# A change to a kernel

A Trainium2 kernel in Tile for eight cores. Each change is traced through the code before it is run; then its result is given, and at the end why.

## The inputs

From the reference program:

~~~python
D_MODEL = 1024
BATCH = 1
SEQ = 256
DEPTH = 2
HEAD_DIM = 64
D_MIX = D_MODEL
DN_HEADS = 6
DN_WIDTH = DN_HEADS * HEAD_DIM
FX_HEADS = 6
FX_WIDTH = FX_HEADS * HEAD_DIM
POOL_GROUPS = 4
POOL_WIDTH = D_MIX - DN_WIDTH - FX_WIDTH
POOL_GROUP_DIM = POOL_WIDTH // POOL_GROUPS
POOL_WINDOWS = (2, 4, 8, 16)
CONV_WIDTH = 4
DN_CHUNK = 64
FX_BLOCK = 128
D_FF = 2816
N_EXPERTS = 8
TOP_K = 2
D_FF_EXPERT = 1536
N_DENSE = (DEPTH + 1) // 2
N_MOE = DEPTH // 2
EPS = 1e-6
N_IN = 4 * DN_WIDTH + 2 * DN_HEADS + 3 * FX_WIDTH + FX_HEADS + POOL_WIDTH
kernel_name = 'hybrid_deltanet_fox_pool_moe'
F32 = jnp.float32
_drawn_inputs = setup_float32
def setup_float32(seed: int = 0) -> dict:
    key = jax.random.key(0)
    ks = list(jax.random.split(key, 32))
    counter = [0]
    def nk():
        counter[0] += 1
        return ks[counter[0] - 1]
    def nrm(shape, scale):
        return scale * jax.random.normal(nk(), shape, F32)
    def gain(shape):
        return 1.0 + nrm(shape, 0.05)
    L = DEPTH
    x = nrm((BATCH, SEQ, D_MODEL), 1.0)
    norm1 = gain((L, D_MODEL))
    w_in = nrm((L, D_MODEL, N_IN), D_MODEL ** -0.5)
    dn_conv = nrm((L, CONV_WIDTH, 3 * DN_WIDTH), CONV_WIDTH ** -0.5)
    dn_a_log = jnp.log(jax.random.uniform(nk(), (L, DN_HEADS), F32, 1.0, 16.0))
    dt0 = jnp.exp(jax.random.uniform(nk(), (L, DN_HEADS), F32, math.log(1e-3), math.log(1e-1)))
    dn_dt_bias = dt0 + jnp.log(-jnp.expm1(-dt0))
    dn_onorm = gain((L, HEAD_DIM))
    fx_qnorm = gain((L, HEAD_DIM))
    fx_knorm = gain((L, HEAD_DIM))
    fx_f_bias = 2.0 + nrm((L, FX_HEADS), 0.5)
    pool_w = nrm((L, POOL_GROUPS, POOL_GROUP_DIM, POOL_GROUP_DIM), POOL_GROUP_DIM ** -0.5)
    pool_scale = 1.0 + nrm((L, POOL_WIDTH), 0.1)
    w_out = nrm((L, D_MIX, D_MODEL), 0.5 * D_MIX ** -0.5)
    norm2 = gain((L, D_MODEL))
    ffn_gate = nrm((N_DENSE, D_MODEL, D_FF), D_MODEL ** -0.5)
    ffn_up = nrm((N_DENSE, D_MODEL, D_FF), D_MODEL ** -0.5)
    ffn_down = nrm((N_DENSE, D_FF, D_MODEL), 0.5 * D_FF ** -0.5)
    router = nrm((N_MOE, D_MODEL, N_EXPERTS), D_MODEL ** -0.5)
    moe_gate = nrm((N_MOE, N_EXPERTS, D_MODEL, D_FF_EXPERT), D_MODEL ** -0.5)
    moe_up = nrm((N_MOE, N_EXPERTS, D_MODEL, D_FF_EXPERT), D_MODEL ** -0.5)
    moe_down = nrm((N_MOE, N_EXPERTS, D_FF_EXPERT, D_MODEL), 0.5 * D_FF_EXPERT ** -0.5)
    return {'x': x, 'norm1': norm1, 'w_in': w_in, 'dn_conv': dn_conv, 'dn_a_log': dn_a_log,
            'dn_dt_bias': dn_dt_bias, 'dn_onorm': dn_onorm, 'fx_qnorm': fx_qnorm, 'fx_knorm': fx_knorm,
            'fx_f_bias': fx_f_bias, 'pool_w': pool_w, 'pool_scale': pool_scale, 'w_out': w_out,
            'norm2': norm2, 'ffn_gate': ffn_gate, 'ffn_up': ffn_up, 'ffn_down': ffn_down,
            'router': router, 'moe_gate': moe_gate, 'moe_up': moe_up, 'moe_down': moe_down}
def setup_float32(seed=0):
    import zlib
    import numpy as np
    out = dict(_drawn_inputs(seed))
    spreads = {}
    factors = {'fx_qnorm': 3.781, 'fx_knorm': 3.669}
    for name, (base, spread) in spreads.items():
        noise = np.random.default_rng([zlib.crc32(name.encode()), seed]).standard_normal(out[name].shape)
        drawn = base * np.exp(spread * noise) if base else spread * noise
        out[name] = __import__('jax').numpy.asarray(drawn.astype(out[name].dtype))
    for name, factor in factors.items():
        out[name] = (out[name] * factor).astype(out[name].dtype)
    return out
def setup_inputs():
    return {k: jnp.asarray(v).astype(jnp.bfloat16) for k, v in setup_float32(0).items()}
~~~

## The kernel

This version passes the check below. Parts that the changes do not touch are left out, as marked.

~~~python
import contextlib
import concourse.bass as bass
from concourse import mybir
F32 = mybir.dt.float32
BF = mybir.dt.bfloat16
I32 = mybir.dt.int32
AF = mybir.ActivationFunctionType
OP = mybir.AluOpType
AX = mybir.AxisListType
ET = mybir.EngineType
GROUPS = [list(range(8))]
AX8 = ("core_a", "core_b", "hbm")
EPS = 1e-6
NEG = -1.0e30
CLAMP = 40.0
LNEXP = "natural_log_exp_and_others"
def input_shard_spec():
    return {
        "w_out": (None, None, AX8),
        "ffn_gate": (None, None, AX8),
        "ffn_up": (None, None, AX8),
        "ffn_down": (None, AX8, None),
        "router": (None, AX8, None),
        "moe_gate": (None, AX8, None, None),
        "moe_up": (None, AX8, None, None),
        "moe_down": (None, AX8, None, None),
    }
def kernel(tc, ins, outs):
    nc = tc.nc
    with (
        tc.sbuf_pool(name="const", bufs=1) as cp,
        tc.sbuf_pool(name="work", bufs=1) as wp,
        tc.psum_pool(name="psum", bufs=2) as pp,
        nc.allow_low_precision("bf16 operands with fp32 accumulation"),
    ):
        with tc.manual_schedule(engines={ET.PE, ET.Activation, ET.DVE, ET.Pool}):
            _body(tc, nc, ins, outs[0], cp, wp, pp)
def _body(tc, nc, ins, out, cp, wp, pp):
    V, A, G, PE, SP = nc.vector, nc.scalar, nc.gpsimd, nc.tensor, nc.sync
    mm = PE.matmul
    def ct(shape, dt, name):
        return cp.tile(shape, dt, name=name)
    def wt(shape, dt, name, bufs=1):
        return wp.tile(shape, dt, name=name, tag=name, bufs=bufs)
    def ps(tag, shape, dt=F32):
        return pp.tile(shape, dt, name="ps_" + tag, tag=tag, bufs=1 if tag in ("c0", "c1") else 2)
    def rng(v, lo, hi):
        return nc.s_assert_within(v, lo, hi, skip_runtime_bounds_check_because="function of the core index in range(8)")
    def off(eng):
        pid = eng.partition_id()
        is6 = rng(eng.snap((pid * 43) >> 8), 0, 1)
        is7 = rng(eng.snap((pid + 1) >> 3), 0, 1)
        h = rng(eng.snap(pid - is6 - is7), 0, 5)
        return pid, is6, is7, h
    def spin(n, rhs=None, tag="pj"):
        w = 512 if rhs is None else 256
        p = ps(tag, [128, 512])
        for i in range(n):
            mm(p[:, 0:w], lhsT=warm[:, 0:128], rhs=warm[:] if rhs is None else rhs,
               start=True, stop=True)
    D = slice(0, 64)
    H = slice(64, 128)
    warm = ct([128, 512], BF, "warm")
    V.memset(warm[:], 0.0)
    pidv, is6v, is7v, hv = off(V)
    stg0 = ct([8, 128], BF, "stg0")
    A.dma_start(out=stg0[:], in_=ins["norm1"][0].rearrange("(k p) -> k p", p=128))
    A.preload_act_table_set(LNEXP)
    xtok = cp.tile([128, 2, 1024], BF, name="xtok", tag="ag", bufs=3)
# ... lines 70 to 73 left out
    for l in range(2):
        W3.append(cp.tile([128, 8, 3, 128], BF, name=f"W3_{l}", tag=f"W3_{l}"))
# ... lines 76 to 78 left out
    def load_wab(l, e):
        e.dma_start(out=wab[:, l, :, 0:12], in_=wv[l][:, :, 1536:1548])
        e.dma_start(out=wab[:, l, :, 12:18], in_=wv[l][:, :, 2700:2706])
    load_wab(0, A)
    stga = ct([24, 384], BF, "stga")
    A.dma_start(out=stga[:], in_=ins["dn_conv"].rearrange("l t (b c) -> (l t b) c", b=3))
    pb3 = ct([70, 3, 12], BF, "pb3")
    def load_pb3():
      for j, nm in enumerate(("dn_dt_bias", "dn_a_log", "fx_f_bias")):
        SP.dma_start(out=pb3[64:70, j, :], in_=ins[nm].rearrange("l h -> (l h)").unsqueeze(0).to_broadcast([6, 12]))
    pid, is6, is7, h = off(SP)
    def load_w3(l, b):
        if b == 0:
            o1 = h * 64 + is6 * (2706 - 320) + is7 * 128
            o2 = h * 64 + 1548 + is6 * (2770 - 1868) + is7 * 128
        else:
            o1 = h * 64 + 384 * b
            o2 = h * 64 + 1548 + 384 * b
        SP.dma_start(out=W3[l][:, :, b, 0:64], in_=wv[l][:, :, bass.ds(rng(SP.snap(o1), 0, 2898), 64)])
        SP.dma_start(out=W3[l][:, :, b, 64:128], in_=wv[l][:, :, bass.ds(rng(SP.snap(o2), 0, 2898), 64)])
    def load_w4(l):
        SP.dma_start(out=W4[l][:, :, 0:64], in_=wv[l][:, :, bass.ds(h * 64 + 1152, 64)])
# ... lines 101 to 119 left out
    def load_wo(l):
        wo = ins["w_out"][l]
        SP.dma_start(out=Wo[l][0:64, 0:6, 0:128], in_=wo[0:384, :].rearrange("(k p) c -> p k c", p=64))
        SP.dma_start(out=Wo[l][64:128, 0:6, 0:128], in_=wo[384:768, :].rearrange("(k p) c -> p k c", p=64))
        SP.dma_start(out=Wo[l][:, 6:8, 0:128], in_=wo[768:1024, :].rearrange("(k p) c -> p k c", p=128))
# ... lines 125 to 145 left out
    def load_moe(k):
        SP.dma_start(out=Mg[:, k:k + 2, :], in_=mg[:, k:k + 2, :])
        SP.dma_start(out=Mu[:, k:k + 2, :], in_=mu[:, k:k + 2, :])
    def load_moe_mid():
        V.memset(Mg[0:1, 2:6:2, 0:1], 0.0)
        V.memset(Mu[0:1, 2:6:2, 0:1], 0.0)
        load_moe(2)
        load_moe(4)
    def load_moe_rest():
        V.memset(Mg[0:1, 0:8:6, 0:1], 0.0)
        V.memset(Mu[0:1, 0:8:6, 0:1], 0.0)
        V.memset(Md[0:1, 0:8:4, 0:1], 0.0)
        for k in (0, 6):
            load_moe(k)
        for k in (0, 4):
            SP.dma_start(out=Md[:, k:k + 4, :], in_=md[:, k:k + 4, :])
    def load_moe_last():
        V.memset(Md[0:1, 8, 0:1], 0.0)
        SP.dma_start(out=Md[:, 8:12, :], in_=md[:, 8:12, :])
    spin(5)
    io_i = ct([128, 128], F32, "io_i")
    G.iota(io_i[:], pattern=[[1, 128]], base=0, channel_multiplier=0, allow_small_or_imprecise_dtypes=True)
    io_p = ct([128, 1], I32, "io_p")
    G.iota(io_p[:], pattern=[[0, 1]], base=0, channel_multiplier=1)
    epst = ct([128, 1], F32, "epst")
    G.memset(epst[:], EPS)
    R = slice(64, 70)
    clampt = ct([128, 1], F32, "clampt")
    G.memset(clampt[:], CLAMP)
    e6 = ct([70, 6], F32, "e6")
    G.memset(e6[R, :], 1.0)
    G.affine_select(out=e6[R, :], in_=e6[R, :], pattern=[[-1, 6]], compare_op=OP.is_equal,
                    fill=0.0, base=0, channel_multiplier=1)
    keep = ct([70, 256], BF, "keep")
    G.memset(keep[R, :], 1.0)
    TLF = ct([128, 128], F32, "TLF")
# ... lines 182 to 201 left out
    G.memset(tab[64:128, 4, 7:8], 16.0)
    bd = ct([128, 128], BF, "bd")
    G.memset(bd[:], 0.0)
    G.memset(bd[0:64, 0:64], 1.0)
    G.memset(bd[64:128, 64:128], 1.0 / 64)
    pwb = ct([128, 2, 128], BF, "pwb")
    U = ct([128, 2, 128], BF, "U")
# ... lines 209 to 215 left out
    V.tensor_copy(io_pf[:], io_p[:])
    ident = ct([128, 128], BF, "ident")
    V.tensor_scalar(ident[:], io_i[:], io_pf[:], None, OP.is_equal)
    identf = ct([128, 128], F32, "identf")
    V.tensor_scalar(identf[:], io_i[:], io_pf[:], None, OP.is_equal)
    jb = ct([128, 8], I32, "jb")
    jf = ct([128, 8], F32, "jf")
    for i, sh in enumerate((1, 4)):
        V.tensor_scalar(jb[:, i:i + 1], io_p[:], sh, None, OP.arith_shift_right)
    V.tensor_copy(jf[:, 0:2], jb[:, 0:2])
    def rsqrt(o, i, scale=1.0, post=-0.5):
        A.activation(o, i, AF.Ln, bias=epst[0:o.shape[0], :], scale=scale)
        A.activation(o, o, AF.Exp, scale=post)
    xT0 = cp.tile([128, 8, 256], BF, name="xT0", tag="ag", bufs=3)
    lmask = ct([128, 3, 128], BF, "lmask")
    for i, b in enumerate((2, 16)):
        vi = wt([128, 128], F32, "vi", 2)
        G.iota(vi[:], pattern=[[1, 128 // b], [0, b]], base=0, channel_multiplier=0,
               allow_small_or_imprecise_dtypes=True)
        G.tensor_scalar(lmask[:, 2 - 2 * i, :], vi[:], jf[:, i:i + 1], None, OP.is_equal)
    gT = ct([128, 8], F32, "gT")
    pg0 = ps("pj", [128, 8], BF)
    PE.transpose(pg0[:], stg0[:], ident[0:8, 0:8])
    V.tensor_copy(gT[:], pg0[:])
    junk = cp.tile([128, 8, 128], BF, name="junk", tag="agh", bufs=4)
    ss0 = ct([128, 2], F32, "ss0")
    for b in range(2):
        A.activation(junk[:].rearrange("p a b -> p (a b)"), xtok[:, b, :], AF.Square, accum_out=ss0[:, b:b + 1])
    rsqrt(ss0[:], ss0[:], 1.0 / 1024)
    stgA = ct([24, 64], BF, "stgA")
    for q, tag in enumerate(("c0", "c1", "fx", "pj")):
        if q == 2:
            V.tensor_copy(stgA[:], stga[:, bass.ds(hv * 64, 64)])
        px = ps(tag, [128, 2, 256], BF)
        for b in range(2):
# ... lines 251 to 253 left out
        for k in range(2):
# ... lines 255 to 257 left out
            else:
                A.activation(xT0[:, kk, :], px[:, k, :], AF.Copy, scale=gT[:, kk:kk + 1])
    def w4_cols(l):
        for j, (c0, s0) in enumerate(((hv, 0), (hv + 6, 1), (hv + 12, 2))):
            V.tensor_copy(W4[l][:, :, 64 + s0:70:3], wab[:, l, :, bass.ds(c0, 1)].to_broadcast([128, 8, 2]))
    cdiag = ct([64, 24, 128], BF, "cdiag")
# ... lines 264 to 266 left out
    def conv_cols():
        p = ps("sx", [64, 24], BF)
        PE.transpose(p[:], stgA[:], ident[0:24, 0:24])
        return p
    def conv_diags(l):
        for b in (1, 0, 2):
            conv_diag(l, b)
    def conv_diag(l, b):
        r = b * 8 + l * 4
        t = l * 12 + b
        c0 = 64 if b == 2 else 0
        G.tensor_tensor(cdiag[:, r:r + 4, c0:c0 + 64], ident[0:64, 0:64].unsqueeze(1).to_broadcast([64, 4, 64]),
                        sA_[:, t:t + 10:3].unsqueeze(2).to_broadcast([64, 4, 64]), OP.mult)
    pcc = conv_cols()
    spin(2)
    dg = wt([128, 2, 128], F32, "dg")
    for b in range(2):
# ... lines 284 to 287 left out
    def ecol(i):
        return e6[R, i:i + 1]
    rc_ = ct([70, 18], F32, "rc_")
    def rcol(i):
        return rc_[R, i:i + 1]
    V.tensor_tensor(rcol(0), ecol(0), ecol(3), OP.add)
    V.tensor_tensor(rcol(1), ecol(1), ecol(4), OP.add)
    V.tensor_scalar(rcol(2), rcol(0), 2.0, -1.0, OP.mult, OP.add)
    V.tensor_scalar(rcol(3), rcol(1), -1.0, 1.0, OP.mult, OP.add)
    V.scalar_tensor_tensor(rcol(10), ecol(2), -1.0, ecol(5), OP.mult, OP.subtract)
    V.tensor_scalar(rcol(8), ecol(0), -1.0, None, OP.mult)
    V.tensor_copy(rcol(9), ecol(3))
    V.tensor_tensor(rcol(15), ecol(3), ecol(4), OP.add)
    V.tensor_scalar(bcol[R, :], ecol(4), -1.0, None, OP.mult)
    fb = ct([70, 1], F32, "fb")
    V.tensor_tensor(fb[R, :], ecol(5), ecol(4), OP.subtract)
    mP = ct([128, 128], BF, "mP")
    mF = ct([128, 128], BF, "mF")
    sel = ct([128, 5], F32, "sel")
    hsel = sel[:, 0:1]
    psel = ct([128, 1], F32, "psel")
    nhsel = ct([128, 1], F32, "nhsel")
    def scan_consts():
        V.tensor_scalar(mP[:], io_i[:], io_pf[:], NEG, OP.is_lt, OP.mult)
        V.tensor_scalar(keep[R, :], keep[R, :], rcol(3), None, OP.mult)
    def sel_consts():
        V.tensor_copy(sel[:], tab[:, :, bass.ds(pidv, 1)].rearrange("p a o -> p (a o)"))
    def attn_consts():
        V.tensor_scalar(psel[:], hsel, -1.0, 1.0, OP.mult, OP.add)
        V.tensor_scalar(nhsel[:], hsel, -0.5, None, OP.mult)
        V.tensor_scalar(mF[:], io_i[:], io_pf[:], NEG, OP.is_gt, OP.mult)
    def more_consts():
        V.tensor_scalar(TLF[R, :], TLF[R, :], ecol(5), None, OP.mult)
    pr0 = ps("fx", [128, 256])
    for b in range(2):
        mm(pr0[:, 128 * b:128 * b + 128], lhsT=onesr[:], rhs=dg[:, b, :], start=True, stop=True)
    r0 = wt([128, 256], F32, "r")
    A.copy(r0[:], pr0[:])
    def first_r():
        return r0
    win = sel[:, 4:5]
    ic16 = ct([128, 16], F32, "ic16")
    pt6 = ct([70, 6], F32, "pt6")
    ea = ct([70, 2], F32, "ea")
    def head_params():
        V.tensor_copy(pt6[R, :], pb3[R, :, :].rearrange("p j (l h) -> p (j l) h", l=2)[:, :, bass.ds(hv, 1)].rearrange("p a o -> p (a o)"))
        V.tensor_scalar(rc_[R, 4:6], pt6[R, 0:2], rcol(0), None, OP.mult)
        V.scalar_tensor_tensor(rc_[R, 4:6], pt6[R, 4:6], rcol(10), rc_[R, 4:6], OP.mult, OP.add)
        A.activation(ea[R, :], pt6[R, 2:4], AF.Exp)
    def counts():
        V.tensor_scalar(ic16[:], io_i[:, 0:16], 1.0, win, OP.add, OP.min)
        V.reciprocal(ic16[:], ic16[:])
    def rscales(l):
        G.tensor_scalar(rcol(11 + l), ea[R, l:l + 1], ecol(0), -1.0, OP.mult, OP.mult)
        G.tensor_scalar(rcol(6 + l), ea[R, l:l + 1], ecol(3), -1.0, OP.mult, OP.mult)
        G.tensor_tensor(rcol(6 + l), rcol(6 + l), fb[R, :], OP.add)
        G.tensor_tensor(rcol(16 + l), rcol(6 + l), rcol(15), OP.mult)
    def masks():
        G.tensor_tensor(lmask[:, 1, :], lmask[:, 0, :], lmask[:, 2, :], OP.subtract)
        same16 = wt([128, 128], BF, "same16")
        upper = wt([128, 128], BF, "upper")
        G.tensor_copy(same16[:], lmask[:, 0, :])
        G.tensor_tensor(lmask[:, 0, :], ident[:], lmask[:, 2, :], OP.subtract)
        G.tensor_scalar(upper[:], io_i[:], io_pf[:], None, OP.is_gt)
        G.tensor_tensor(lmask[:, 0, :], lmask[:, 0, :], upper[:], OP.mult)
        G.tensor_scalar(lmask[:, 2, :], same16[:], -1.0, 1.0, OP.mult, OP.add)
    sT = ct([128, 12], F32, "sT")
    pls_ = ct([128, 2], F32, "pls_")
    scol = ct([128, 2], F32, "scol")
    onq = ct([64, 2], F32, "onq")
    res0 = ct([128, 256], F32, "res0")
    def late_params():
        p = ps("sx", [128, 12], BF)
        PE.transpose(p[:], stag[0:12, :], ident[0:12, 0:12])
        A.copy(sT[:], p[:])
        G.tensor_scalar(sT[:, 0:2], sT[:, 0:2], 0.125, None, OP.mult)
        G.tensor_scalar(onq[:], sT[0:64, 4:6], hsel[0:64, :], None, OP.mult)
        G.tensor_scalar(pls_[:], sT[:, 6:8], psel[:], None, OP.mult)
        G.tensor_scalar(scol[:], pls_[:], hsel, None, OP.add)
        for part, c0 in ((D, 0), (H, 64)):
            G.tensor_tensor(pwb[part, :, c0:c0 + 64], pw0[part], psel[part, :].unsqueeze(2).to_broadcast([64, 2, 64]),
                            OP.mult)
    def residual():
        pidp = PE.partition_id()
        pr = ps("c0", [128, 256])
        for b in range(2):
            mm(pr[:, b * 128:(b + 1) * 128], lhsT=xtok[:, b, bass.ds(pidp * 128, 128)], rhs=ident[:],
               start=True, stop=True)
        A.copy(res0[:], pr[:])
# ... lines 377 to 379 left out
    RI = ct([128, 144], F32, "RI")
# ... lines 381 to 384 left out
    def moe_consts():
        G.tensor_scalar(io1[:], io_i[:], 1.0, None, OP.add)
        G.tensor_scalar(tri[:], io_i[:], io_pf[:], None, OP.is_ge)
        G.memset(onesb[:], 1.0)
        G.memset(RI[:, 136:144], 0.0)
        G.tensor_copy(RI[:, 0:128], identf[:])
        G.tensor_tensor(Wr, Wrb[:], sT[:, 11:12].to_broadcast([128, 8]), OP.mult)
        G.tensor_copy(Wr2[:, 0:8], Wr)
        G.tensor_tensor(Wr2[:, 8:16], Wr, Wr2[:, 0:8], OP.subtract)
    def transpose_wo():
        for q in range(2):
            p = ps("pj", [128, 4, 128], BF)
            for k in range(4):
                PE.transpose(p[:, k, :], Wo[1][:, 4 * q + k, 0:128], ident[:])
            (A.copy if q else V.tensor_copy)(WoT[:, 4 * q:4 * q + 4, :], p[:])
    def router_image():
        p = ps("sx", [128, 8, 16])
        for k in range(8):
            mm(p[:, k, :], lhsT=WoT[:, k, :], rhs=Wr2[:], start=True, stop=True)
        V.tensor_reduce(Mr[:], p[:].rearrange("p k (a e) -> p k e a", a=2), AX.X, OP.add)
        V.tensor_copy(Wo[1][:, :, 128:136], Mr[:])
        V.tensor_tensor(Wo[1][:, :, 136:144], Mr[:], Wo[1][:, :, 128:136], OP.subtract)
    def exchange(sends, name):
        with multi([d for d, *_ in sends]) as send:
            for d, src, kind, pat in sends:
                send(d, src, kind, pat)
# ... lines 411 to 414 left out
            def send(d, src, kind, pat):
                sem = sems.pop(0)
                inc = cc.remote_dma_broadcast_einops(d[:], src, remote_sem=sem, **{kind: pat})
                pend.append((sem, inc, d))
            def wait():
                for sem, inc, d in pend:
                    cc.wait_inc(sem, inc, acquire=[d[:]])
                pend.clear()
# ... lines 423 to 425 left out
    def agtile(name):
        return cp.tile([128, 8, 256], BF, name=name, tag="ag", bufs=3)
    def allgather(src, name):
        dst = agtile(name)
        exchange([(dst, src, "repeat", "R p f -> S p R f")], name)
        return dst
    th = [slice(0, 128), slice(128, 256)]
    def times_g(res, gcol):
        rg = wt([128, 256], F32, "rg")
        V.tensor_scalar(rg[:], res[:], gcol, None, OP.mult)
        return rg
    def share_x(parts_, res, rg, gcol, rname, name, side=None):
# ... lines 438 to 441 left out
        for b in range(2):
            q = parts_(b)
            V.scalar_tensor_tensor(xs[:, th[b]], q[:], gcol, rg[:, th[b]], OP.mult, OP.add)
            V.tensor_tensor(nres[:, th[b]], q[:], res[:, th[b]], OP.add)
            A.activation(sq[:, th[b]], nres[:, th[b]], AF.Square)
        mm(p[:], lhsT=ones16[:], rhs=sq[:], start=True, stop=True)
        ssr = wt([16, 256], BF, "ssr")
        V.tensor_copy(ssr[:], p[:])
        if side:
            side()
        spin(2 if side else 3)
        spin(8, xs[:])
        dst = agtile(name)
        ssa = wt([128, 256], BF, "ssa")
        exchange([(dst, xs[:], "repeat", "R p f -> S p R f"),
                  (ssa, ssr[:], "repeat", "R p f -> S (R p) f")], name)
        return nres, dst, ssa
    def row_rms(ssa):
        p = ps("fx", [128, 256])
        mm(p[:], lhsT=onesh[:], rhs=ssa[:], start=True, stop=True)
        r = wt([128, 256], F32, "r")
        rsqrt(r[:], p[:])
        return r
    JB = ((0, 256, 0), (256, 128, 128))
    def mixer(l, xT, rfun, side=None):
        pad = wt([128, 3, 260], BF, "pad")
        G.memset(pad[:, :, 0:4], 0.0)
        t4 = wt([70, 256], F32, "t4")
        rx = wt([70, 257], F32, "rx")
        G.memset(rx[R, 256:257], 0.0)
        ra = wt([70, 256], F32, "ra")
        sz = wt([64, 256], F32, "sz")
        gz = wt([64, 256], F32, "gz")
        qk = wt([128, 2, 256], BF, "qk")
        vT = wt([128, 256], BF, "vT")
        val = wt([70, 256], F32, "val")
        XR, XL, XLb = (xrow[:, i, :] for i in range(3))
        pj = {}
        def proj(b, tag):
            pj[b] = ps(tag, [128, 256])
            for k in range(8):
                mm(pj[b][:], lhsT=W3[l][:, k, b, :], rhs=xT[:, k, :], start=(k == 0), stop=(k == 7))
        def scaled(b):
            V.tensor_tensor(pad[:, b, 4:260], pj[b][:], r[:], OP.mult)
        pc = {}
        sk = wt([64, 256], F32, "sk")
        sq = wt([128, 256], F32, "sq")
        def conv(b, tag):
            m = 64 if b == 1 else 128
            pc[b] = pc[0] if b == 2 else ps(tag, [m, 256])
            for tau in range(4):
                mm(pc[b][:], lhsT=cdiag[:, b * 8 + l * 4 + tau, 0:m], rhs=pad[D, b, 1 + tau:257 + tau],
                   start=(tau == 0 and b < 2), stop=(tau == 3 and b > 0))
        def sig(t, i, src=None):
            A.activation(t, t if src is None else src, AF.Ln if i == 1 else AF.Exp, **(
                dict(bias=1.0) if i == 1 else dict(scale=-1.0)))
        def clamped(t, b):
            V.tensor_scalar(t, pc[b][:], -CLAMP, None, OP.max)
        if l:
            load_moe_rest()
        pj[1] = ps("pj", [128, 256])
        for k in range(8):
            if l and k == 2:
                r = rfun()
            mm(pj[1][:], lhsT=W3[l][:, k, 1, :], rhs=xT[:, k, :], start=(k == 0), stop=(k == 7))
        if l == 0:
            r = rfun()
        if l == 0:
            head_params()
        scaled(1)
        G.tensor_copy(qk[H, 1, :], pad[H, 1, 4:260])
        if l == 0:
            conv_diag(0, 0)
            rscales(0)
            conv_diag(0, 2)
            scan_consts()
        p4 = ps("pj", [70, 256])
        for k in range(8):
            mm(p4[:], lhsT=W4[l][:, k, :], rhs=xT[:, k, :], start=(k == 0), stop=(k == 7))
        V.tensor_tensor(t4[:], p4[:], r[0:70, :], OP.mult)
        G.tensor_scalar(sz[:], t4[D, :], -CLAMP, None, OP.max)
        ra_ops = [(lambda: A.activation(ra[R, :], t4[R, :], AF.Abs, scale=rcol(2), bias=rcol(4 + l))),
                  (lambda: A.activation(ra[R, :], ra[R, :], AF.Exp, scale=-1.0)),
                  (lambda: A.activation(ra[R, :], ra[R, :], AF.Ln, bias=1.0))]
        conv(1, "fx")
        if l == 0:
            sel_consts()
        clamped(sk[:], 1)
        V.tensor_scalar(rx[R, 0:256], t4[R, :], rcol(2), rcol(4 + l), OP.mult, OP.add)
        for i, f in enumerate(ra_ops):
            f()
            sig(sk[:], i)
        for i in range(3):
            sig(sz[:], i)
        proj(0, "c0")
        if l == 0:
            masks()
            attn_consts()
        scaled(0)
        if l == 0:
            more_consts()
        proj(2, "c1")
        conv(0, "sx")
        if l == 0:
            late_params()
        sqk = wt([128, 2, 256], BF, "sqk")
        rn = wt([128, 2, 256], F32, "rn")
        qn = wt([128, 2, 256], BF, "qn")
        V.scalar_tensor_tensor(rx[R, 0:256], rx[R, 0:256], 0.0, ra[R, :], OP.max, OP.add)
        V.tensor_tensor(qk[D, 1, :], sk[:], pc[1][:], OP.mult)
        V.tensor_tensor_scan(val[R, :], keep[R, :], rx[R, 0:256], 0.0, OP.mult, OP.add)
        V.tensor_tensor(sqk[:, 1, :], qk[:, 1, :], qk[:, 1, :], OP.mult)
        e1 = wt([128, 2], F32, "e1")
        px = ps("fx", [128, 4])
        for j in range(2):
            mm(px[:, j:j + 1], lhsT=rx[R, 1 + 128 * j:129 + 128 * j], rhs=rcol(16 + l), start=True, stop=True)
        spin(1, tag="c0")
        pn1 = ps("pj", [128, 256])
        mm(pn1[:], lhsT=bd[:], rhs=sqk[:, 1, :], start=True, stop=True)
        for j in range(2):
            mm(px[:, 2 + j:3 + j], lhsT=rx[R, 128 * j:128 * j + 128], rhs=bcol[R, :], start=True, stop=True)
        rsqrt(rn[:, 1, :], pn1[:])
        A.activation(e1[:], px[:, 0:2], AF.Exp)
        beta = wt([128, 2], F32, "beta")
        A.activation(beta[:], px[:, 2:4], AF.Exp)
        G.tensor_copy(qk[H, 0, :], pad[H, 0, 4:260])
        A.activation(XL[R, :], val[R, :], AF.Identity, scale=rcol(11 + l), bias=rcol(9))
        V.tensor_scalar(XR[R, :], val[R, :], rcol(6 + l), rcol(8), OP.mult, OP.add)
        V.tensor_scalar(XLb[R, :], val[R, :], rcol(11 + l), rcol(15), OP.mult, OP.add)
        scaled(2)
        if l == 0:
            counts()
        V.scalar_tensor_tensor(qn[:, 1, :], qk[:, 1, :], sT[:, 2 + l:3 + l], rn[:, 1, :], OP.mult, OP.mult)
        Z = 16
        xp = wt([128, Z + 256], F32, "xp")
        G.memset(xp[:, 0:Z], 0.0)
        G.tensor_copy(xp[:, Z:], pad[:, 0, 4:260])
        sA = wt([128, Z + 256], F32, "sA")
        tA = wt([128, Z + 256], F32, "tA")
        G.memset(sA[:, 0:1], 0.0)
        G.tensor_tensor(sA[:, 1:], xp[:, 1:], xp[:, 0:Z + 255], OP.add)
        for w, c in ((2, 1), (4, 2), (8, 3)):
            G.tensor_tensor(tA[:, w:], sA[:, 0:Z + 256 - w], sel[:, c:c + 1].to_broadcast([128, Z + 256 - w]), OP.mult)
            G.tensor_tensor(sA[:, w:], sA[:, w:], tA[:, w:], OP.add)
        def expo_mat(x_, lhs, js=(0, 1)):
            for j in js:
                c0, n, i0 = JB[j]
                mm(x_[:, c0:c0 + n], lhsT=lhs[:, 128 * j:128 * j + 128], rhs=XR[:, i0:i0 + n], start=True, stop=False)
                mm(x_[:, c0:c0 + 128], lhsT=ident[:], rhs=mP[:], start=False, stop=True)
        EP = wt([128, 384], BF, "EP")
        EU = wt([128, 512], BF, "EU")
        XU = ps("c0", [128, 512])
        mm(XU[:, 0:128], lhsT=XR[:, 0:128], rhs=XLb[:, 0:128], start=True, stop=False)
        mm(XU[:, 0:128], lhsT=ident[:], rhs=mF[:], start=False, stop=True)
        mm(XU[:, 128:384], lhsT=XR[:, 128:256], rhs=XLb[:], start=True, stop=False)
        mm(XU[:, 256:384], lhsT=ident[:], rhs=mF[:], start=False, stop=True)
        A.activation(EU[:, 0:384], XU[:, 0:384], AF.Exp)
        spin(1, warm[:, 0:256], tag="c1")
        KK = ps("pj", [128, 512])
        mm(KK[:, 0:128], lhsT=qn[D, 1, 0:128], rhs=qn[D, 1, 0:128], start=True, stop=True)
        mm(KK[:, 128:384], lhsT=qn[D, 1, 128:256], rhs=qn[D, 1, :], start=True, stop=True)
        conv(2, "fx")
        XP = ps("fx", [128, 512])
        expo_mat(XP, XL, (0,))
        def diag(t):
            return t.rearrange("p (a b) -> p a b", a=2)[:, :, 0:128]
        def lm(i):
            return lmask[:, i, :].unsqueeze(1).to_broadcast([128, 2, 128])
        K0 = wt([128, 2, 128], BF, "K0")
        K1 = wt([128, 2, 128], BF, "K1")
        Sl0 = wt([128, 2, 128], BF, "Sl0")
        L1 = wt([128, 2, 128], BF, "L1")
        RH = wt([128, 2, 320], BF, "RH")
        L10 = RH[:, 1, 192:320]
        V.tensor_tensor(K0[:], diag(KK[:]), lm(0), OP.mult)
        V.scalar_tensor_tensor(K1[:], diag(KK[:]), -1.0, lm(1), OP.mult, OP.mult)
        for d in range(2):
            A.activation(Sl0[:, d, :], K0[:, d, :], AF.Copy, scale=e1[:, d:d + 1])
        A.activation(sq[:], pc[0][:], AF.Relu, bias=clampt[:])
        A.activation(sq[:], sq[:], AF.Exp, scale=-1.0, bias=clampt[:])
        V.tensor_tensor(L1[:], diag(EU[:]), K1[:], OP.mult)
        S = wt([128, 2, 128], BF, "S")
        G.tensor_tensor(sA[:, Z:Z + 16], sA[:, Z:Z + 16], ic16[:], OP.mult)
        G.tensor_tensor(sA[:, Z + 16:], sA[:, Z + 16:], ic16[:, 15:16].to_broadcast([128, 240]), OP.mult)
        yp = wt([128, 256], BF, "yp")
        G.tensor_tensor(yp[:], sA[:, Z:], xp[:, Z:], OP.subtract)
        G.tensor_tensor(gz[:], sz[:], t4[D, :], OP.mult)
        G.tensor_scalar(gz[:], gz[:], onq[:, l:l + 1], pls_[D, l:l + 1], OP.mult, OP.add)
        if l == 0:
            rscales(1)
        PT = wt([128, 2, 256], BF, "PT")
        pe = wt([128, 2, 256], BF, "pe")
        nmx = wt([128, 2], F32, "nmx")
        rs = wt([128, 2], F32, "rs")
        rd = wt([128, 2, 128], BF, "rd")
        FT = wt([128, 3, 128], BF, "FT")
        snd = wt([128, 256], BF, "snd")
        sc = [None, None]
        st = {}
        def forget(qb, c0):
            if c0 == 0:
                sc[qb] = ps("sx", [128, 256])
            last = c0 == 128 * qb
            mm(sc[qb][:, c0:c0 + 128], lhsT=TLF[:], rhs=XR[:, c0:c0 + 128], start=(c0 == 0), stop=False)
            if last:
                mm(sc[qb][:, c0:c0 + 128], lhsT=ident[:], rhs=mF[:], start=False, stop=False)
        def scores(qb):
            n = 128 * (qb + 1)
            mm(sc[qb][:, 0:n], lhsT=qn[H, 0, 128 * qb:128 * qb + 128], rhs=qn[H, 1, 0:n], start=False, stop=True)
        def rowmax(qb):
            n = 128 * (qb + 1)
            V.tensor_reduce(nmx[:, qb:qb + 1], sc[qb][:, 0:n], AX.X, OP.max, negate=True)
        def expo(qb):
            n = 128 * (qb + 1)
            A.activation(pe[:, qb, 0:n], sc[qb][:, 0:n], AF.Exp, bias=nmx[:, qb:qb + 1], accum_out=rs[:, qb:qb + 1])
        def norm(qb):
            V.reciprocal(rs[:, qb:qb + 1], rs[:, qb:qb + 1])
            if qb:
                A.activation(rd[:, qb, :], ident[:], AF.Copy, scale=rs[:, qb:qb + 1])
            else:
                V.tensor_scalar(rd[:, qb, :], ident[:], rs[:, qb:qb + 1], None, OP.mult)
        def after_a1():
            sig(sq[:], 1)
            sig(sq[:], 2)
            V.scalar_tensor_tensor(S[:], diag(KK[:]), -1.0, diag(EU[:]), OP.mult, OP.mult)
            V.tensor_tensor(RH[:, :, 0:128], S[:], lm(2), OP.mult)
            V.scalar_tensor_tensor(L10, KK[:, 128:256], -1.0, EU[:, 128:256], OP.mult, OP.mult)
            expo_mat(XP, XL, (1,))
        def after_b1():
            V.tensor_tensor(vT[H], sq[H], pc[0][H], OP.mult)
            V.tensor_tensor(qk[D, 0, :], sq[D], pc[0][D], OP.mult)
        def after_c1():
            ptv = ps("pj", [128, 2, 128], BF)
            for j in range(2):
                PE.transpose(ptv[:, j, 0:64], vT[H, 128 * j:128 * j + 128], ident[H, H])
            for j in range(2):
                PE.transpose(ptv[:, j, 64:128], pad[H, 2, 4 + 128 * j:132 + 128 * j], ident[H, H])
            st["ptv"] = ptv
            V.tensor_tensor(sqk[:, 0, :], qk[:, 0, :], qk[:, 0, :], OP.mult)
            V.tensor_scalar(RH[:, 0, 128:192], ptv[:, 0, 0:64], beta[:, 0:1], hsel, OP.mult, OP.mult)
        def after_d1():
            V.tensor_scalar(RH[:, 1, 128:192], st["ptv"][:, 1, 0:64], beta[:, 1:2], hsel, OP.mult, OP.mult)
            pn0 = ps("pj", [128, 256])
            mm(pn0[:], lhsT=bd[:], rhs=sqk[:, 0, :], start=True, stop=True)
            rsqrt(rn[:, 0, :], pn0[:])
            forget(1, 0)
        def after_a2():
            A.activation(EP[:], XP[:, 0:384], AF.Exp)
            V.tensor_scalar(Vf[:, :, 64:128], st["ptv"][:, :, 64:128], hsel, None, OP.mult)
            V.scalar_tensor_tensor(qn[:, 0, :], qk[:, 0, :], sT[:, l:l + 1], rn[:, 0, :], OP.mult, OP.mult)
            forget(1, 128)
            forget(0, 0)
        def after_b2():
            scores(1)
            scores(0)
            rowmax(1)
        def after_c2():
            expo(1)
            QK = ps("pj", [128, 512])
            for j, (c0, n, i0) in enumerate(JB):
                mm(QK[:, c0:c0 + n], lhsT=qn[D, 1, 128 * j:128 * j + 128], rhs=qn[D, 0, i0:i0 + n],
                   start=True, stop=True)
            st["QK"] = QK
            rowmax(0)
        def products():
            expo(0)
            V.tensor_tensor(PT[:, 0, :], st["QK"][:, 0:256], EP[:, 0:256], OP.mult)
            V.tensor_tensor(PT[:, 1, 0:128], st["QK"][:, 256:384], EP[:, 256:384], OP.mult)
            norm(1)
        def pools():
            st["po"] = [ps("pj", [128, 128]) for _ in range(2)]
            st["pf"] = ps("fx", [128, 256])
            for b in range(2):
                mm(st["po"][b][:], lhsT=pwb[:, l, :], rhs=yp[:, th[b]], start=True, stop=False)
            mm(st["pf"][:], lhsT=pwb[:, l, :], rhs=yp[:], start=True, stop=False)
        I_ = ident[:]
        MT, M_ = slice(0, 128), slice(128, 256)
        def stage(build, name, ws, spins=0, n=448):
            out_ = []
            for d, w in enumerate(ws):
                p = ps(f"c{d}", [128, w])
                build(p, d, w)
                t = wt([128, n], BF, f"{name}{d}")
                (V.tensor_copy if d == 0 else A.copy)(t[:, 0:w], p[:])
                out_.append(t)
            for _ in range(spins):
                mm(XP[:, 384:512], lhsT=warm[:, 0:128], rhs=warm[:, 0:128], start=True, stop=True)
            return out_
        def acc(o, *terms):
            for i, (a_, b_) in enumerate(terms):
                mm(o, lhsT=a_, rhs=b_, start=(i == 0), stop=(i == len(terms) - 1))
        def square(t):
            def build(p, d, w):
                z = t[d][:, 256:w]
                acc(p[:, 256:w], (I_, z), (t[d][:, MT], z))
                acc(p[:, M_], (t[d][:, MT], t[d][:, M_]))
                acc(p[:, MT], (t[d][:, M_], t[d][:, MT]))
            return build
        def last_square(t):
            def build(p, d, w):
                z = t[d][:, 256:w + 128]
                acc(p[:, 128:w], (I_, z), (t[d][:, MT], z))
                acc(p[:, MT], (t[d][:, M_], t[d][:, MT]))
            return build
        def first1(p, d, w):
            s0 = Sl0[:, d, :]
            acc(p[:, 256:384], (I_, I_), (s0, I_))
            acc(p[:, M_], (I_, L1[:, d, :]), (s0, L1[:, d, :]))
            acc(p[:, MT], (L1[:, d, :], I_), (L1[:, d, :], s0))
        def final1(p, d, w):
            z = G1[d][:, 128:256]
            acc(p[:], (z, I_), (z, G1[d][:, MT]))
        def first2(p, d, w):
            acc(p[:, 128:w], (T[d][:], RH[:, d, 0:w - 128]))
            acc(p[:, MT], (RH[:, d, 0:128], T[d][:]))
# ... lines 757 to 762 left out
        T = stage(final1, "ed", (128, 128), n=128, spins=1)
# ... lines 764 to 770 left out
        def fox0():
            ppt = ps("fx", [128, 3, 128])
            for i, (qb, k0) in enumerate(((0, 0), (1, 0), (1, 128))):
                mm(ppt[:, i, :], lhsT=pe[:, qb, k0:k0 + 128], rhs=rd[:, qb, :], start=True, stop=True)
            V.tensor_tensor(og[:, th[0]], pos_[0][D], gz[:, th[0]], OP.mult)
            V.tensor_copy(FT[:], ppt[:])
        def fox():
            pf = st["pf"]
            mm(pf[:], lhsT=Vf[:, 0, :], rhs=FT[:, 0:2, :].rearrange("p a b -> p (a b)"), start=False, stop=False)
            mm(pf[:, 128:256], lhsT=Vf[:, 1, :], rhs=FT[:, 2, :], start=False, stop=True)
        y = [G2[d][:, 128:192] for d in range(2)]
        W2 = G2[1][:, 192:320]
        pu = ps("c0", [128, 64])
        acc(pu[:], (I_, y[0]), (G2[0][:, MT], y[0]))
        V.tensor_copy(U[:, 0, 0:64], pu[:])
        pw_ = ps("c1", [128, 192])
        acc(pw_[:, 0:128], (W2, I_), (W2, G2[1][:, MT]))
        mm(pw_[:, 128:192], lhsT=I_, rhs=y[1], start=True, stop=False)
        mm(pw_[:, 128:192], lhsT=G2[1][:, MT], rhs=y[1], start=False, stop=False)
        WT = wt([128, 128], BF, "WT")
        A.copy(WT[:], pw_[:, 0:128])
        products()
        for _ in range(4):
            mm(XP[:, 384:512], lhsT=warm[:, 0:128], rhs=warm[:, 0:128], start=True, stop=True)
        mm(pw_[:, 128:192], lhsT=WT[:], rhs=U[:, 0, 0:64], start=False, stop=True)
        V.tensor_copy(U[:, 1, 0:64], pw_[:, 128:192])
        norm(0)
        pools()
        pos_ = st["po"]
        for b in range(2):
            mm(pos_[b][:], lhsT=U[:, 0, :], rhs=PT[:, 0, th[b]], start=False, stop=(b == 0))
        mm(pos_[1][:], lhsT=U[:, 1, :], rhs=PT[:, 1, 0:128], start=False, stop=True)
        osq = wt([128, 256], BF, "osq")
        og = wt([64, 256], F32, "sk")
        rno = wt([70, 256], F32, "ra")[0:64, :]
        A.activation(osq[:, 0:128], pos_[0][:], AF.Square)
        A.activation(osq[:, 128:256], pos_[1][:], AF.Square)
        fox0()
        pn2 = ps("c0", [128, 256])
        mm(pn2[:, 0:128], lhsT=bd[:], rhs=osq[:, 0:128], start=True, stop=True)
        V.tensor_tensor(og[:, th[1]], pos_[1][D], gz[:, th[1]], OP.mult)
        mm(pn2[:, 128:256], lhsT=bd[:], rhs=osq[:, 128:256], start=True, stop=True)
        fox()
        A.activation(rno[:], pn2[D, :], AF.Ln, bias=epst[0:64], scale=1.0 / 64)
        A.activation(rno[:], rno[:], AF.Exp, scale=nhsel[D, :])
        A.activation(snd[H], st["pf"][H], AF.Copy, scale=scol[H, l:l + 1])
        V.tensor_tensor(snd[D, :], og[:], rno[:], OP.mult)
        spin(6)
        if side:
            side()
        spin(6, snd[:])
        return snd
    def wout(o, b):
        p = ps(("c0", "c1")[b], [128, 128])
        for k in range(8):
            mm(p[:], lhsT=Wo[0][:, k, :], rhs=o[:, k, th[b]], start=(k == 0), stop=(k == 7))
        return p
    snd = mixer(0, xT0, first_r)
    residual()
    rg = times_g(res0, sT[:, 10:11])
    spin(2)
    o = allgather(snd[:], "o0")
    res1, xT, ssa = share_x(lambda b: wout(o, b), res0, rg, sT[:, 10:11], "res1", "xg1")
    moe_consts()
    rg = times_g(res1, sT[:, 9:10])
    hid = wt([128, 3, 256], BF, "hid")
    c0 = 0
    r = None
    for j, n in enumerate((128, 128, 96)):
        pg = ps("pj", [128, 256])
        pu = ps("sx", [128, 256])
        for k in range(8):
# ... lines 843 to 859 left out
    parts = [cp.tile([128, 8, 128], BF, name=f"part{t}", tag="agh", bufs=4) for t in range(2)]
    rcs = [cp.tile([128, 8, 128], BF, name=f"rc0{t}", tag="agh", bufs=4) for t in range(2)]
    pds = {}
    pieces = {(0, 0): (0, 4, "c1"), (0, 1): (4, 2, "fx"), (0, 2): (6, 2, "c0"),
              (1, 0): (0, 4, "pj"), (1, 1): (4, 2, "sx"), (1, 2): (6, 2, "fx")}
    def down(t, i, js):
        c0, n_, tag = pieces[t, i]
        if js[0] == 0:
            pds[t, i] = ps(tag, [128, n_, 128])
        for j in js:
            n = (128, 128, 96)[j]
            for c in range(n_):
                mm(pds[t, i][:, c, :], lhsT=Wd[0:n, j, 128 * (c0 + c):128 * (c0 + c) + 128],
                   rhs=hid[0:n, j, 128 * t:128 * t + 128], start=(j == 0 and c == 0), stop=(j == 2 and c == n_ - 1))
    def emit(t, i):
        c0, n_, _ = pieces[t, i]
        (V.tensor_copy if i == 1 else A.copy)(parts[t][:, c0:c0 + n_, :], pds[t, i][:])
# ... lines 877 to 890 left out
    spin(4, tag="sx")
    def total(t):
        p = ps(("c0", "c1")[t], [128, 128])
        for k in range(8):
            mm(p[:], lhsT=ident[:], rhs=rcs[t][:, k, :], start=(k == 0), stop=(k == 7))
        return p
    res2, xT, ssa = share_x(total, res1, rg, sT[:, 9:10], "res2", "xg2", router_image)
    pts = []
    def router_base():
        for b in range(2):
            pts.append(ps(("c0", "c1")[b], [128, 144]))
            mm(pts[b][:], lhsT=res2[:, th[b]], rhs=RI[:], start=True, stop=False)
    snd = mixer(1, xT, lambda: row_rms(ssa), router_base)
    o = allgather(snd[:], "o1")
    CAP = 96
# ... lines 906 to 918 left out
    x6 = cp.tile([128, 8, 2, 128], BF, name="x6", tag="ag", bufs=3)
# ... lines 920 to 949 left out
    late = cp.tile([128, 8, 3, 128], BF, name="late", tag="W3_0")
# ... lines 951 to 953 left out
    def crowd():
        pc8 = ps("fx", [128, 8])
        for b in range(2):
            mm(pc8[:], lhsT=onesb[:], rhs=in8[:, b, :], start=(b == 0), stop=(b == 1))
        V.tensor_reduce(cntf[:], pc8[0:1, :], AX.X, OP.max)
        V.tensor_copy(cnt[:], cntf[:])
    def gates():
        V.tensor_tensor(d3[:, :, 0:1], mine, m8[:, :, 0:1], OP.subtract)
        V.tensor_tensor(d3[:, :, 1:2], m8[:, :, 1:2], m8[:, :, 0:1], OP.subtract)
        for b in range(2):
            A.activation(d3[:, b, :], d3[:, b, :], AF.Exp, scale=rcl[:, b:b + 1])
        V.tensor_scalar(den[:], d3[:, :, 1:2], 1.0, None, OP.add)
        V.reciprocal(den[:], den[:])
        V.tensor_tensor(gate[:].unsqueeze(2), d3[:, :, 0:1], den[:], OP.mult)
        V.tensor_tensor(gate[:], gate[:], inb[:], OP.mult)
    pga = cp.tile([CAP, 8, 2, 128], BF, name="pga", tag="ag", bufs=3)
    rcs = [cp.tile([CAP, 8, 64], BF, name=f"rc1{h}", tag="agh", bufs=4) for h in range(2)]
    fin = ct([128, 2, 128], BF, "fin")
    fo_t = cp.tile([128, 8, 3, 128], BF, name="fo_t", tag="W3_1")
    fo_f = fo_t[:].rearrange("p a b c -> p (a b c)")
    fos = [fo_f[:, 1024 * b:1024 * b + 1024].rearrange("p (k c) -> p k c", k=8) for b in range(2)]
    def expert(base, send):
        po_ = pcs
        if base:
# ... lines 978 to 987 left out
        pq = [ps(tag, [128, 2, CAP]) for tag in ("pj", "sx", "c0", "c1")]
# ... lines 989 to 1007 left out
            pg = ps("pj", [128, 2, CAP])
# ... lines 1009 to 1039 left out
        po = {(b, h): ps(("pj", "sx")[b], [128, 64]) for b in range(2) for h in range(2)}
# ... lines 1041 to 1050 left out
    def store():
        for b in range(2):
            SP.dma_start(out=out[0, 128 * b:128 * b + 128, :], in_=fos[b][:].rearrange("p k c -> p (k c)"))
# ... lines 1054 to 1061 left out
        for base in (CAP, 2 * CAP):
# ... lines 1063 to 1072 left out
~~~

## The check

Each version is built for the chip and then run in the instruction-level simulator with its race detector on. The run must end, and the outputs must be finite and agree with the reference within bounds. A version can fail by a data race, a semaphore race, a deadlock, NaN or inf, wrong values, a read of memory that it has not written, or a refusal by the build. The simulator fills memory that was never written with NaN and refuses most reads of bytes that still belong to an earlier tile. Tile gives a tile its slot at its first write; tiles of one tag take their slots in the order in which the code first writes them, while other ready work may be reordered; a deadlock over slots is found when the kernel is built.

## Change 1, to the kernel above

~~~diff
--- before.py
+++ after.py
@@ -228,11 +228,12 @@
         A.activation(o, o, AF.Exp, scale=post)
     xT0 = cp.tile([128, 8, 256], BF, name="xT0", tag="ag", bufs=3)
     lmask = ct([128, 3, 128], BF, "lmask")
-    for i, b in enumerate((2, 16)):
-        vi = wt([128, 128], F32, "vi", 2)
-        G.iota(vi[:], pattern=[[1, 128 // b], [0, b]], base=0, channel_multiplier=0,
-               allow_small_or_imprecise_dtypes=True)
-        G.tensor_scalar(lmask[:, 2 - 2 * i, :], vi[:], jf[:, i:i + 1], None, OP.is_equal)
+    def block_masks():
+        for i, b in enumerate((2, 16)):
+            vi = wt([128, 128], F32, "vi", 2)
+            G.iota(vi[:], pattern=[[1, 128 // b], [0, b]], base=0, channel_multiplier=0,
+                   allow_small_or_imprecise_dtypes=True)
+            G.tensor_scalar(lmask[:, 2 - 2 * i, :], vi[:], jf[:, i:i + 1], None, OP.is_equal)
     gT = ct([128, 8], F32, "gT")
     pg0 = ps("pj", [128, 8], BF)
     PE.transpose(pg0[:], stg0[:], ident[0:8, 0:8])
@@ -312,9 +313,9 @@
         V.tensor_scalar(keep[R, :], keep[R, :], rcol(3), None, OP.mult)
     def sel_consts():
         V.tensor_copy(sel[:], tab[:, :, bass.ds(pidv, 1)].rearrange("p a o -> p (a o)"))
-    def attn_consts():
         V.tensor_scalar(psel[:], hsel, -1.0, 1.0, OP.mult, OP.add)
         V.tensor_scalar(nhsel[:], hsel, -0.5, None, OP.mult)
+    def attn_consts():
         V.tensor_scalar(mF[:], io_i[:], io_pf[:], NEG, OP.is_gt, OP.mult)
     def more_consts():
         V.tensor_scalar(TLF[R, :], TLF[R, :], ecol(5), None, OP.mult)
@@ -469,6 +470,8 @@
         t4 = wt([70, 256], F32, "t4")
         rx = wt([70, 257], F32, "rx")
         G.memset(rx[R, 256:257], 0.0)
+        if l == 0:
+            block_masks()
         ra = wt([70, 256], F32, "ra")
         sz = wt([64, 256], F32, "sz")
         gz = wt([64, 256], F32, "gz")
@@ -519,27 +522,21 @@
         for k in range(8):
             mm(p4[:], lhsT=W4[l][:, k, :], rhs=xT[:, k, :], start=(k == 0), stop=(k == 7))
         V.tensor_tensor(t4[:], p4[:], r[0:70, :], OP.mult)
-        G.tensor_scalar(sz[:], t4[D, :], -CLAMP, None, OP.max)
-        ra_ops = [(lambda: A.activation(ra[R, :], t4[R, :], AF.Abs, scale=rcol(2), bias=rcol(4 + l))),
-                  (lambda: A.activation(ra[R, :], ra[R, :], AF.Exp, scale=-1.0)),
-                  (lambda: A.activation(ra[R, :], ra[R, :], AF.Ln, bias=1.0))]
         conv(1, "fx")
         if l == 0:
             sel_consts()
+        A.activation(ra[R, :], t4[R, :], AF.Abs, scale=rcol(2), bias=rcol(4 + l))
         clamped(sk[:], 1)
         V.tensor_scalar(rx[R, 0:256], t4[R, :], rcol(2), rcol(4 + l), OP.mult, OP.add)
-        for i, f in enumerate(ra_ops):
-            f()
+        for i in range(3):
             sig(sk[:], i)
-        for i in range(3):
-            sig(sz[:], i)
+        A.activation(ra[R, :], ra[R, :], AF.Exp, scale=-1.0)
+        A.activation(ra[R, :], ra[R, :], AF.Ln, bias=1.0)
         proj(0, "c0")
         if l == 0:
             masks()
-            attn_consts()
+        G.tensor_scalar(sz[:], t4[D, :], -CLAMP, None, OP.max)
         scaled(0)
-        if l == 0:
-            more_consts()
         proj(2, "c1")
         conv(0, "sx")
         if l == 0:
@@ -547,17 +544,19 @@
         sqk = wt([128, 2, 256], BF, "sqk")
         rn = wt([128, 2, 256], F32, "rn")
         qn = wt([128, 2, 256], BF, "qn")
+        V.tensor_tensor(qk[D, 1, :], sk[:], pc[1][:], OP.mult)
+        V.tensor_tensor(sqk[:, 1, :], qk[:, 1, :], qk[:, 1, :], OP.mult)
         V.scalar_tensor_tensor(rx[R, 0:256], rx[R, 0:256], 0.0, ra[R, :], OP.max, OP.add)
-        V.tensor_tensor(qk[D, 1, :], sk[:], pc[1][:], OP.mult)
         V.tensor_tensor_scan(val[R, :], keep[R, :], rx[R, 0:256], 0.0, OP.mult, OP.add)
-        V.tensor_tensor(sqk[:, 1, :], qk[:, 1, :], qk[:, 1, :], OP.mult)
+        if l == 0:
+            attn_consts()
+        pn1 = ps("pj", [128, 256])
+        mm(pn1[:], lhsT=bd[:], rhs=sqk[:, 1, :], start=True, stop=True)
+        spin(1, tag="c0")
         e1 = wt([128, 2], F32, "e1")
         px = ps("fx", [128, 4])
         for j in range(2):
             mm(px[:, j:j + 1], lhsT=rx[R, 1 + 128 * j:129 + 128 * j], rhs=rcol(16 + l), start=True, stop=True)
-        spin(1, tag="c0")
-        pn1 = ps("pj", [128, 256])
-        mm(pn1[:], lhsT=bd[:], rhs=sqk[:, 1, :], start=True, stop=True)
         for j in range(2):
             mm(px[:, 2 + j:3 + j], lhsT=rx[R, 128 * j:128 * j + 128], rhs=bcol[R, :], start=True, stop=True)
         rsqrt(rn[:, 1, :], pn1[:])
@@ -568,10 +567,8 @@
         A.activation(XL[R, :], val[R, :], AF.Identity, scale=rcol(11 + l), bias=rcol(9))
         V.tensor_scalar(XR[R, :], val[R, :], rcol(6 + l), rcol(8), OP.mult, OP.add)
         V.tensor_scalar(XLb[R, :], val[R, :], rcol(11 + l), rcol(15), OP.mult, OP.add)
+        V.scalar_tensor_tensor(qn[:, 1, :], qk[:, 1, :], sT[:, 2 + l:3 + l], rn[:, 1, :], OP.mult, OP.mult)
         scaled(2)
-        if l == 0:
-            counts()
-        V.scalar_tensor_tensor(qn[:, 1, :], qk[:, 1, :], sT[:, 2 + l:3 + l], rn[:, 1, :], OP.mult, OP.mult)
         Z = 16
         xp = wt([128, Z + 256], F32, "xp")
         G.memset(xp[:, 0:Z], 0.0)
@@ -593,10 +590,10 @@
         XU = ps("c0", [128, 512])
         mm(XU[:, 0:128], lhsT=XR[:, 0:128], rhs=XLb[:, 0:128], start=True, stop=False)
         mm(XU[:, 0:128], lhsT=ident[:], rhs=mF[:], start=False, stop=True)
-        mm(XU[:, 128:384], lhsT=XR[:, 128:256], rhs=XLb[:], start=True, stop=False)
+        mm(XU[:, 256:384], lhsT=XR[:, 128:256], rhs=XLb[:, 128:256], start=True, stop=False)
         mm(XU[:, 256:384], lhsT=ident[:], rhs=mF[:], start=False, stop=True)
+        mm(XU[:, 128:256], lhsT=XR[:, 128:256], rhs=XLb[:, 0:128], start=True, stop=True)
         A.activation(EU[:, 0:384], XU[:, 0:384], AF.Exp)
-        spin(1, warm[:, 0:256], tag="c1")
         KK = ps("pj", [128, 512])
         mm(KK[:, 0:128], lhsT=qn[D, 1, 0:128], rhs=qn[D, 1, 0:128], start=True, stop=True)
         mm(KK[:, 128:384], lhsT=qn[D, 1, 128:256], rhs=qn[D, 1, :], start=True, stop=True)
@@ -608,27 +605,25 @@
         def lm(i):
             return lmask[:, i, :].unsqueeze(1).to_broadcast([128, 2, 128])
         K0 = wt([128, 2, 128], BF, "K0")
-        K1 = wt([128, 2, 128], BF, "K1")
         Sl0 = wt([128, 2, 128], BF, "Sl0")
         L1 = wt([128, 2, 128], BF, "L1")
         RH = wt([128, 2, 320], BF, "RH")
         L10 = RH[:, 1, 192:320]
         V.tensor_tensor(K0[:], diag(KK[:]), lm(0), OP.mult)
-        V.scalar_tensor_tensor(K1[:], diag(KK[:]), -1.0, lm(1), OP.mult, OP.mult)
         for d in range(2):
             A.activation(Sl0[:, d, :], K0[:, d, :], AF.Copy, scale=e1[:, d:d + 1])
         A.activation(sq[:], pc[0][:], AF.Relu, bias=clampt[:])
         A.activation(sq[:], sq[:], AF.Exp, scale=-1.0, bias=clampt[:])
-        V.tensor_tensor(L1[:], diag(EU[:]), K1[:], OP.mult)
         S = wt([128, 2, 128], BF, "S")
+        V.scalar_tensor_tensor(S[:], diag(KK[:]), -1.0, diag(EU[:]), OP.mult, OP.mult)
+        V.tensor_tensor(L1[:], S[:], lm(1), OP.mult)
+        if l == 0:
+            counts()
+            more_consts()
         G.tensor_tensor(sA[:, Z:Z + 16], sA[:, Z:Z + 16], ic16[:], OP.mult)
         G.tensor_tensor(sA[:, Z + 16:], sA[:, Z + 16:], ic16[:, 15:16].to_broadcast([128, 240]), OP.mult)
         yp = wt([128, 256], BF, "yp")
         G.tensor_tensor(yp[:], sA[:, Z:], xp[:, Z:], OP.subtract)
-        G.tensor_tensor(gz[:], sz[:], t4[D, :], OP.mult)
-        G.tensor_scalar(gz[:], gz[:], onq[:, l:l + 1], pls_[D, l:l + 1], OP.mult, OP.add)
-        if l == 0:
-            rscales(1)
         PT = wt([128, 2, 256], BF, "PT")
         pe = wt([128, 2, 256], BF, "pe")
         nmx = wt([128, 2], F32, "nmx")
@@ -663,14 +658,15 @@
         def after_a1():
             sig(sq[:], 1)
             sig(sq[:], 2)
-            V.scalar_tensor_tensor(S[:], diag(KK[:]), -1.0, diag(EU[:]), OP.mult, OP.mult)
             V.tensor_tensor(RH[:, :, 0:128], S[:], lm(2), OP.mult)
             V.scalar_tensor_tensor(L10, KK[:, 128:256], -1.0, EU[:, 128:256], OP.mult, OP.mult)
             expo_mat(XP, XL, (1,))
         def after_b1():
+            sig(sz[:], 0)
             V.tensor_tensor(vT[H], sq[H], pc[0][H], OP.mult)
             V.tensor_tensor(qk[D, 0, :], sq[D], pc[0][D], OP.mult)
         def after_c1():
+            sig(sz[:], 1)
             ptv = ps("pj", [128, 2, 128], BF)
             for j in range(2):
                 PE.transpose(ptv[:, j, 0:64], vT[H, 128 * j:128 * j + 128], ident[H, H])
@@ -684,6 +680,7 @@
             pn0 = ps("pj", [128, 256])
             mm(pn0[:], lhsT=bd[:], rhs=sqk[:, 0, :], start=True, stop=True)
             rsqrt(rn[:, 0, :], pn0[:])
+            sig(sz[:], 2)
             forget(1, 0)
         def after_a2():
             A.activation(EP[:], XP[:, 0:384], AF.Exp)
@@ -691,6 +688,10 @@
             V.scalar_tensor_tensor(qn[:, 0, :], qk[:, 0, :], sT[:, l:l + 1], rn[:, 0, :], OP.mult, OP.mult)
             forget(1, 128)
             forget(0, 0)
+            G.tensor_tensor(gz[:], sz[:], t4[D, :], OP.mult)
+            G.tensor_scalar(gz[:], gz[:], onq[:, l:l + 1], pls_[D, l:l + 1], OP.mult, OP.add)
+            if l == 0:
+                rscales(1)
         def after_b2():
             scores(1)
             scores(0)
~~~

### Trace

1. The hunks, in order.
   - Hunk 1 wraps the `vi`/`lmask` iota loop in `block_masks()`. It touches tag `vi` (2 slots) and `lmask` planes 2 and 0.
   - Hunk 2 moves the `psel` and `nhsel` writes from `attn_consts` to `sel_consts`.
   - Hunk 3 calls `block_masks()` in `mixer` at l=0, after the `rx` memset.
   - Hunk 4 drops `ra_ops`, issues Abs early and the other two `ra` steps after the `sk` sigmoid, removes the early `sz` sigmoid, and places the `sz` clamp after `masks()`. The old `attn_consts` and `more_consts` calls go.
   - Hunk 5 moves `qk[D,1]` and `sqk[:,1]` ahead of the `rx` update, puts `attn_consts` after the scan, and puts `pn1` and the c0 spin before `px`.
   - Hunk 6 moves `qn[:,1]` before `scaled(2)` and drops the early `counts()`.
   - Hunk 7 splits the 256-wide `XU` matmul in two, reorders it, and removes the c1 spin.
   - Hunk 8 removes `K1`, writes `S` early, forms `L1` from `S`, places `counts()` and `more_consts()`, and removes the `gz` ops and `rscales(1)`.
   - Hunks 9 to 11 spread the three `sz` sigmoid steps over `after_b1`, `after_c1` and `after_d1`, and put `gz` and `rscales(1)` in `after_a2`.

2. `block_masks`. Is `lmask` written before it is read? `jf[:, 0:2]` comes from the Vector copy far above. At l=0 Pool issues the iota for b=2 into the first `vi` slot and fills `lmask[:, 2, :]`, then the iota for b=16 into the second and fills `lmask[:, 0, :]`. The first printed reader is `G.tensor_tensor(lmask[:, 1, :], lmask[:, 0, :], lmask[:, 2, :], OP.subtract)` in `masks()`, later in the same mixer. Layer 1 does not rewrite the planes, so the processed masks survive. `b` and `i` are now local, and each later printed use binds its own.

3. `psel` and `nhsel`. `sel_consts()` writes `sel`, then both columns from `hsel = sel[:, 0:1]`. The readers `G.tensor_scalar(pls_[:], sT[:, 6:8], psel[:], ...)` and the `pwb` products are in `late_params`, which is called after `conv(0, "sx")`. `sel_consts` comes after `conv(1, "fx")`, so the writer leads. `nhsel` is read only near the end by the `rno` Exp.

4. The `ra` chain. Abs reads `t4[R]`, `rcol(2)` and `rcol(4 + l)`; `head_params` has already written columns 4:6. Then `sk` runs Exp, Ln, Exp, and `ra` runs Exp, Ln. The reader `V.scalar_tensor_tensor(rx[R, 0:256], ..., ra[R, :], OP.max, OP.add)` follows in the code. Could the interleaving make Vector and Scalar wait on each other? Scalar needs `t4` and the clamped `sk`, both Vector results issued before Vector's first need of `sk` or `ra`. No cycle closes.

5. The `qk`, `sqk`, scan and `pn1` order. `sqk[:, 1, :]` reads all 128 partitions of `qk[:, 1, :]`. The upper half comes from `G.tensor_copy(qk[H, 1, :], pad[H, 1, 4:260])` and the lower half from the line just above. TensorE then issues `pn1`, the c0 spin, and `px`. Slots:
   - `pj` (2 slots) serves `pj[1]`, `p4`, `pn1`, `KK`. `pn1` waits for `pj[1]`, released by `scaled(1)`; `KK` waits for `p4`, released by the `t4` product.
   - `fx` gives `pc[1]` one slot and `px` the other. `XP` reuses the slot of `pc[1]`, whose last reader is now the earlier `qk[D, 1]` product.
   - c0 (1 slot) serves `proj(0)`, the spin, and `XU`. The spin waits for `scaled(0)`, which Vector issues before the `qk` product.
   
   The first write of each tile comes after the last access of the tile it replaces.

6. `mF` and the scan. `keep` is finished by `scan_consts` before `p4`. `mF` is now written after the scan, and its first reader is `mm(XU[:, 0:128], lhsT=ident[:], rhs=mF[:], ...)`, further on. `rx[R, 256:257]`, read by `px` at j=1 through columns 129:257, was zeroed at the mixer's start.

7. `qn[:, 1]` before `scaled(2)`. It needs `rn[:, 1]`, hence `pn1`; neither needs `pad[:, 2]`. `sT[:, 2 + l]` was copied in `late_params`. `conv(2)` follows `scaled(2)` in the code. `pj[2]` holds c1 until `scaled(2)`, and the next printed c1 user is a stage. The removed c1 spin carried no data, and its only wait was for that same release, which a later c1 tile must meet itself.

8. The split `XU`. The tile is [128,512] fp32, 2048 bytes, one bank. The Trainium skill's PSUM page says a start flag clears the written bits of the whole bank but keeps the data. The new order is:
   - 0:128 starts, and `mF` adds there.
   - 256:384 starts, clearing the bits of 0:128, which needs no further add.
   - `mF` adds at 256:384 while that range's bits are set.
   - 128:256 starts and stops alone.
   
   Would moving 128:256 inside have broken the sum? It comes after the `mF` add, so no group is open when the bits are cleared. All of 0:384 is written before `A.activation(EU[:, 0:384], XU[:, 0:384], AF.Exp)`.

9. `S` and `L1`. Formerly `L1 = EU * (-KK * lm1)`; now `S = -KK * EU`, then `L1 = S * lm1`. `diag` takes columns 0:128 and 256:384, written in both `KK` and `EU`. `S` has one PSUM input and one SBUF input, as the PSUM page requires of Vector. `EU` is finite at masked places, since the masked exponent carries -1e30. There is one bf16 intermediate in each form. The old `after_a1` computed this same `S` from the same operands; `RH` and `first1` read `S` and `L1` later. The old `K1` name has no remaining printed use.

10. `counts` and `more_consts`. `ic16` uses `win = sel[:, 4:5]`, written by `sel_consts`; both Vector lines precede `G.tensor_tensor(sA[:, Z:Z + 16], ..., ic16[:], OP.mult)`. Pool waits for a Vector op that follows `S` in Vector's queue; `S` depends on TensorE and Scalar. Does anything before `S` need Pool's later work? `K0` needs `lm(0)` from `masks()`, which Pool issued earlier, so no loop forms. `TLF` is scaled once at l=0, before `forget(1, 0)` in `after_d1`.

11. `sz` and `gz`. The clamp writes `sz` on Pool; Scalar applies Exp with scale -1, Ln with bias 1, then Exp with scale -1: steps 0, 1, 2, in `after_b1`, `after_c1`, `after_d1`. The clamp at -40 bounds the first Exp. `gz` on Pool reads `sz`, `t4`, `onq`, `pls_`, all SBUF and partitions 0 to 63. The lines that call these helpers are left out (757-762, 764-770); the dataflow `vT`, `ptv`, `rn`, `qn` fits only the order b1, c1, d1, a2. `gz` is first read in `fox0`, printed after `products()` and the `st["po"]` groups.

12. Lifetimes. `t4` and `sz` now live until `after_a2`. Their tags are not reused within the mixer: `og` takes `sk` and `rno` takes `ra`, both finished by then. In layer 1 the new `t4` follows layer 0's last read. `rscales(1)` writes columns 12, 7 and 17 of `rc_`, used only at l=1; layer 0 uses 11, 6 and 16.

13. Weighing. No step left a missing writer, an open PSUM group, or a slot held past its successor. The riskiest new access is Pool's late read of `sz` in `after_a2`; it is covered by `sig(sz[:], 2)` in `after_d1`, given the helper order above. The `XU` reorder is closed by its `mF` add preceding the 128:256 start. What remains uncertain is the left-out call lines. The forecast is a pass.

Verdict before the run: it passes the check (chance of passing: 90 in 100).

### Result

The version passed the check.

## Why change 1 passed

A near version read memory that it had not written, or went out of bounds:

~~~text
concourse.bass_interp.WorkerFailure: Worker process crashed during simulation: 1 (exit code 1), 2 (exit code 1), 3 (exit code 1), 4 (exit code 1), 5 (exit code 1), 6 (exit code 1), 7 (exit code 1), 8 (exit code 1)
Worker 1 raised RuntimeError: Attempt to read data for sbuf tensor psel_317 (id: 64) accessed memory that's uninitialized
(The other workers' errors are in this exception's `raised`, and on stderr.)
~~~

From that version to this one:

~~~diff
--- before.py
+++ after.py
@@ -314,7 +314,7 @@
     def sel_consts():
         V.tensor_copy(sel[:], tab[:, :, bass.ds(pidv, 1)].rearrange("p a o -> p (a o)"))
-    def attn_consts():
         V.tensor_scalar(psel[:], hsel, -1.0, 1.0, OP.mult, OP.add)
         V.tensor_scalar(nhsel[:], hsel, -0.5, None, OP.mult)
+    def attn_consts():
         V.tensor_scalar(mF[:], io_i[:], io_pf[:], NEG, OP.is_gt, OP.mult)
     def more_consts():
~~~

The change moves the `attn_consts()` call from before `scaled(0)` to after the scan `V.tensor_tensor_scan(val[R, :], ...)`. `late_params()` stays where it was, after `conv(0, "sx")` and before the `sqk` tile, so it now runs ahead of `attn_consts()`. It reads `psel` in `G.tensor_scalar(pls_[:], sT[:, 6:8], psel[:], None, OP.mult)` and again in the `pwb` products.

Had the `psel` line stayed inside `attn_consts`, that read would have come before any write of the tile. The near version has exactly that arrangement: its only difference is that `V.tensor_scalar(psel[:], hsel, -1.0, 1.0, OP.mult, OP.add)` and the `nhsel` line stand under `attn_consts`. Its message names the tile: `sbuf tensor psel_317` "accessed memory that's uninitialized". The reading instruction is not named; the `pls_` line is the likely one, being the first printed reader.

The passing version writes both columns in `sel_consts()`, directly after `sel[:]`, which supplies `hsel`. That call follows `conv(1, "fx")`, ahead of `late_params()`. The rule comes from the check and the message: for ordinary reads like this Pool one, a tile must be written before an instruction that reads it in code order. `mF` alone remains in `attn_consts`, and its first printed reader is the later `XU` matmul.

On a chip. No chip run of this version is shown, and a pass in the simulator leaves that open.

The trace in hindsight. Step 3 decided it: it puts `sel_consts` ahead of `late_params` and names the `pls_` and `pwb` readers. It did not say that the late `attn_consts` call is what makes the move necessary, and step 13 ranked Pool's read of `sz` as the riskiest access instead. Step 9's "the masked exponent carries -1e30" holds, since `mF` is added to both diagonal blocks. Steps 11 and 13 rested on the left-out helper calls; the pass settles that order for the simulator.

To carry over. When a call that initialises several constants is moved later, list the readers of each constant between the old and new call sites; any constant read there must be written by a call that still comes earlier.
